# A change to a kernel

A Trainium2 kernel in raw Bass. Each change is traced through the code before it is run; then its result is given, and at the end why.

## The inputs

From the reference program:

~~~python
D_MODEL = 1024
BATCH = 1
SEQ = 128
DEPTH = 1
DEC_BATCH = 1
DEC_SEQ = 512
PAST_LEN = 128
GRID_W = 64
EPS = 1e-6
D_A = D_MODEL // 4
NH_A = 4
HD_A = D_A // NH_A
CHUNK = 128
D_B = D_MODEL // 2
HD_B = 64
NH_B = D_B // HD_B
NA_WIN_R = 8
NA_WIN_C = 16
ATTN_SCALE = HD_B ** -0.5
D_C = D_MODEL - D_A - D_B
SSM_CH = 16
SSM_G = D_C // SSM_CH
SSM_P = 64
DT_MIN = 0.001
DT_MAX = 0.1
D_IN = 2 * D_A + 3 * D_B + D_C
IN_SPLITS = (2 * D_A, 2 * D_A + D_B, 2 * D_A + 2 * D_B, 2 * D_A + 3 * D_B)
N_EXPERTS = 64
TOP_K = 8
N_EXP_GROUPS = 8
TOPK_GROUPS = 4
D_EXPERT = 256
D_SHARED = 256
ROUTE_SCALE = 2.5
MOE_BLOCK = 128
kernel_name = 'hybrid_prefix_diffusion_step'
~~~

The reference program's inputs, by name, type and shape:

~~~text
x_prompt: float32 [1, 128, 1024]
x_sample: float32 [1, 512, 1024]
cache_k: float32 [1, 1, 128, 8, 64]
cache_v: float32 [1, 1, 128, 8, 64]
state_ssm_re: float32 [1, 1, 2, 16, 64]
state_ssm_im: float32 [1, 1, 2, 16, 64]
c: float32 [1, 1024]
c_ctx: float32 [1024]
g_pre_mix: float32 [1, 1024]
g_post_mix: float32 [1, 1024]
g_pre_ffn: float32 [1, 1024]
g_post_ffn: float32 [1, 1024]
w_ada: float32 [1, 1024, 6144]
b_ada: float32 [1, 6144]
w_in: float32 [1, 1024, 2304]
w_out: float32 [1, 1024, 1024]
sgu_g: float32 [1, 256]
w_sp: float32 [1, 4, 128, 128]
b_sp: float32 [1, 4, 128]
rpb: float32 [1, 8, 15, 31]
ssm_a_re: float32 [1, 2, 16, 64]
ssm_a_im: float32 [1, 2, 16, 64]
ssm_log_dt: float32 [1, 2, 16]
ssm_b_re: float32 [1, 2, 16, 64, 16]
ssm_b_im: float32 [1, 2, 16, 64, 16]
ssm_c_re: float32 [1, 2, 16, 16, 64]
ssm_c_im: float32 [1, 2, 16, 16, 64]
ssm_d: float32 [1, 256]
w_glu: float32 [1, 256, 256]
b_glu: float32 [1, 256]
w_router: float32 [1, 1024, 64]
b_router: float32 [1, 64]
w_e_gate: float32 [1, 64, 1024, 256]
w_e_up: float32 [1, 64, 1024, 256]
w_e_down: float32 [1, 64, 256, 1024]
w_s_gate: float32 [1, 1024, 256]
w_s_up: float32 [1, 1024, 256]
w_s_down: float32 [1, 256, 1024]
~~~

## The kernel

This version passes the check below. Parts that the changes do not touch are left out, as marked.

~~~python
from contextlib import ExitStack
import numpy as np
import concourse.bass as bass
from concourse import mybir
F32 = mybir.dt.float32
BF16 = mybir.dt.bfloat16
I32 = mybir.dt.int32
ALU = mybir.AluOpType
ACT = mybir.ActivationFunctionType
AX = mybir.AxisListType
P = 128
D = 1024
KD = D // P
LAT, CTX = 512, 128
TOK = LAT + CTX
NT = TOK // P
CTX_T = NT - 1
D_A, D_B, D_C = 256, 512, 256
# ... lines 19 to 22 left out
WIN = 16
QC = P // GR
KC = 32
KC0 = [0, 8, 24, 32]
KEYS = GR * KC
KIND = [0, 1, 1, 2]
SHIFT = 16
BW = SHIFT + KC
# ... lines 31 to 35 left out
SL = CL + 1 + CC + 1
NR = SL - 1
NE, TOPK, NG, TOPG = 64, 8, 8, 4
# ... lines 39 to 61 left out
class Chain:
    def __init__(self, sem):
        self.sem, self.n = sem, 0
# ... lines 65 to 67 left out
    def __call__(self, ins):
        self.n += 1
        ins.then_inc(self.sem, 1)
        self.eng.wait_ge(self.sem, self.n)
def project(nc, k, a):
    bank, ring, hT, ident = k.bank, k.ring, k.hT, k.ident
    scope = ExitStack()
    sem = k.scoped_sem(scope)
    sb = k.scoped(scope)
    X = k.mixed_flat.rearrange("p (t n) -> p t n", t=NT)
# ... lines 78 to 84 left out
    ss, rms, rstd = (sb(n, [P, NT]) for n in ("ss", "rms", "rstd"))
# ... lines 86 to 109 left out
    junk = A[:, 2048:2048 + D]
# ... lines 111 to 149 left out
    at = {job: n for n, job in enumerate(jobs)}
# ... lines 151 to 153 left out
    before = {what: [w for w, z in loads if z == slot and use_of[w] == use_of[what] - 1] for what, slot in loads}
# ... lines 155 to 158 left out
    block = scope.enter_context(nc.Block())
    @block.sync
    def _(sp):
        for v, c in enumerate((a["c_ctx"].rearrange("(p k) -> p k", k=KD), a["c"][0].rearrange("(p k) -> p k", k=KD))):
# ... lines 163 to 170 left out
        for t in range(NT):
            sp.dma_start(X[:, t, :], x_src[t]).then_inc(x_in[t], 16)
        load("ada", 0)
        load("ada", 1)
        sp.dma_start(bT[:, :, :], a["b_ada"][0][0:2 * D].rearrange("(g p k) -> p g k", g=2, k=KD)).then_inc(bT_in, 16)
# ... lines 176 to 179 left out
        n_in = 0
        def s5_load(dst, src):
            nonlocal n_in
            n_in += 1
            sp.dma_start(dst, src).then_inc(s5_in, 16)
        for i, prm in enumerate((a["ssm_a_re"], a["ssm_a_im"])):
# ... lines 186 to 190 left out
        for tile, pair in ((bre_im, (a["ssm_b_re"], a["ssm_b_im"])), (bim_re, (a["ssm_b_im"], a["ssm_b_re"]))):
            for h, prm in enumerate(pair):
                s5_load(tile[:, h * NS * CH:(h + 1) * NS * CH], prm[0].rearrange("d g p c -> (d g) (p c)"))
        for i, (top, low) in enumerate(((a["ssm_c_re"], a["ssm_c_im"]), (a["ssm_c_im"], a["ssm_c_re"]))):
            for h, prm in enumerate((top, low)):
# ... lines 196 to 199 left out
        assert n_in == NS5
# ... lines 201 to 245 left out
    def _(pool):
        pl = k.pool_chain.on(pool)
        pool.memset(cS[:, :, :], 0.0).then_inc(cs_zero, 1)
        pl(pool.memset(ident[:, :], 0.0))
        pl(pool.affine_select(out=ident[:, :], in_=ident[:, :], compare_op=ALU.not_equal, fill=1.0,
# ... lines 251 to 275 left out
        def fetch(c):
            part = slice(512 * c, 512 * c + 512)
            pool.dma_start(brow[:, c % 2, :], a["b_ada"][0][part].partition_broadcast(2)).then_inc(row_in[c % 2], 16)
            if c // 2 in group_gain:
                half = slice((c % 2) * 512, (c % 2) * 512 + 512)
                pool.dma_start(grow[:, c % 2, :], group_gain[c // 2][0][half].partition_broadcast(2)).then_inc(row_in[c % 2], 16)
# ... lines 282 to 302 left out
    def _(act):
# ... lines 304 to 317 left out
        for t in range(NT):
# ... lines 319 to 321 left out
            act.activation(junk, X[:, t, :], ACT.Square, accum_out=ss[:, t:t + 1]).then_inc(sq_done, 1)
        act.wait_ge(sq_done, NT)
        act.activation(rms[:, :], ss[:, :], ACT.Sqrt, bias=k.eps[:, :], scale=1.0 / D).then_inc(rms_done, 1)
        for n, (kind, i) in enumerate(jobs):
# ... lines 326 to 352 left out
            elif kind in "qk":
                j, part = i
                dst = k.qT if kind == "q" else k.kT
                tok = slice(0, LAT) if part == 0 else slice(LAT, TOK)
# ... lines 357 to 365 left out
            elif kind == "v":
# ... lines 367 to 370 left out
                dst = vt[i % 2] if i < CTX_T else k.vctx
                act.activation(dst[:, :], src[:, :], ACT.Copy).then_inc(acc_taken, 1)
                act.wait_ge(acc_taken, n + 1)
                to = k.vD[i * P:(i + 1) * P, :] if i < CTX_T else k.outs["new_v"][0, 0].rearrange("s h d -> s (h d)")
# ... lines 375 to 382 left out
    def _(dve):
# ... lines 384 to 386 left out
        v(dve.reciprocal(rstd[:, :], rms[:, :]))
        for t in range(NT):
            ts(X[:, t, :], X[:, t, :], rstd[:, t:t + 1], None, ALU.mult).then_inc(xn_ready, 1)
        dve.wait_ge(mt_ready, 4)
        dve.wait_ge(bT_in, 32)
        both = [P, 2, KD, 2]
# ... lines 393 to 396 left out
        for vec, tok in ((1, slice(0, LAT)), (0, slice(LAT, TOK))):
# ... lines 398 to 407 left out
        early, late = (bank[z][:, lo:lo + n * GD].rearrange("p (c g) -> p g c", g=GD) for z, lo, n in b2_at)
# ... lines 409 to 423 left out
        for i, dst in enumerate((C1, C2)):
# ... lines 425 to 480 left out
        def matrix(powers_r, powers_i, m1, m2, op):
            for d in range(2):
                g = slice(d * G, (d + 1) * G)
                w = slice(d * G * P, (d + 1) * G * P)
# ... lines 485 to 493 left out
        for g in range(G):
            last = tt(Dg[:, g, :], dB[:, g * CH:(g + 1) * CH], ident[0:CH, 0:CH], ALU.mult)
# ... lines 496 to 509 left out
        for _ in range(3):
# ... lines 511 to 517 left out
        while n <= CL:
# ... lines 519 to 534 left out
        gate = slice(D_A, 2 * D_A)
        dve.wait_ge(acc_taken, at[("pa", NT - 1)] + 1)
        for t in range(NT):
            last = dve.bn_stats(stats[:, t, :], k.z[:, t, gate])
# ... lines 539 to 546 left out
        half = WIN // 2
        ts(m1, dd, float(half), None, ALU.is_lt)
        v(ts(m2, jj[:, :], float(WIN), None, ALU.is_lt))
        v(tt(m1, m1, m2, ALU.max))
        v(ts(m2, dd, float(-half), None, ALU.is_ge))
# ... lines 552 to 555 left out
        ts(m1, dd, float(half), None, ALU.is_ge)
        v(ts(m2, jj[:, :], float(WIN), None, ALU.is_ge))
        v(tt(m1, m1, m2, ALU.max))
        v(ts(m2, dd, float(WIN + half), None, ALU.is_lt))
# ... lines 560 to 563 left out
        for t in range(NT):
            last = ts(k.z[:, t, gate], k.z[:, t, gate], mv[:, t, 0:1], grstd[:, t:t + 1], ALU.subtract, ALU.mult)
        v(last)
        dve.wait_ge(s5_in, 16 * NS5)
        tt(k.z[:, :, gate], k.z[:, :, gate], k.sgu_b[:, :].unsqueeze(1).to_broadcast([P, NT, D_A]),
# ... lines 569 to 576 left out
    def _(pe):
# ... lines 578 to 583 left out
        def end(ins):
            nonlocal n_job
            ins.then_inc(acc_ready, 1)
# ... lines 587 to 590 left out
        def ada(c):
# ... lines 592 to 597 left out
            end(last)
        def turned_sum(c):
            pe.wait_ge(acc_taken, at[("ada", c)] + 1)
            g, lane = c // 2, slice(64 * (c % 2), 64 * (c % 2) + 64)
# ... lines 602 to 605 left out
        def mod(c):
            pe.wait_ge(acc_taken, at[("ada", c)] + 1)
            end(pe.matmul(begin("mod", c)[0:2, :], lhsT=sel4[:, :], rhs=pt[c % 2][:, :], start=True, stop=True))
# ... lines 609 to 611 left out
        for t in range(NT):
            pe.wait_ge(xn_ready, t + 1)
            for h in range(2):
                out = begin("xT", (t, h))
                for kk in range(4):
                    last = pe.transpose(out[:, kk * P:(kk + 1) * P], X[:, t, 4 * h + kk:D:KD], ident[:, :])
                end(last)
# ... lines 619 to 626 left out
        for t in range(NT):
            if t == 2:
                pe.wait_ge(s5_in, 16 * NS5)
                for i in range(2):
                    pe.transpose(bank[5][:, i * GD:(i + 1) * GD], aa[:, i, :], ident[0:GD, 0:GD])
                pe.transpose(bank[5][:, 2 * GD:3 * GD], h0s[:, :], ident[0:GD, 0:GD]).then_inc(s5_t, 1)
                for c in range(CH):
                    pe.transpose(bank[3][:, c * GD:(c + 1) * GD], bre_im[:, c:2 * NS * CH:CH], ident[0:GD, 0:GD])
                for c in range(CH):
                    z, lo, _ = b2_at[c >= B2_EARLY]
                    col = lo + (c if c < B2_EARLY else c - B2_EARLY) * GD
                    last = pe.transpose(bank[z][:, col:col + GD], bim_re[:, c:2 * NS * CH:CH], ident[0:GD, 0:GD])
                last.then_inc(b_t, 1)
                for i, out in enumerate((bank[6], bank[4])):
                    for q in range(4):
                        last = pe.transpose(out[:, q * P:(q + 1) * P], cc[i][:, q, :], ident[:, :])
                last.then_inc(c_t, 1)
            out = begin("pa", t)
            for kk in range(KD):
                if t in (0, CTX_T):
# ... lines 647 to 649 left out
            end(last)
# ... lines 651 to 657 left out
        def s5_kernels():
            pe.wait_ge(X_ready, 1)
            for n in range(GD // 4):
                if n >= 2:
                    pe.wait_ge(XT_taken, n - 1)
                for g in range(4):
                    last = pe.transpose(bank[3 + n % 2][:, g * P:(g + 1) * P], A[:, (4 * n + g) * P:(4 * n + g + 1) * P],
                                        ident[:, :])
                last.then_inc(XT_t, 1)
            pe.wait_ge(XT_taken, GD // 4)
            for g in range(G):
                col = slice(g * CH, (g + 1) * CH)
# ... lines 670 to 675 left out
        def columns(what, w, js):
            for j in js:
                for part, (lo, n) in enumerate(((0, LAT), (LAT, CTX))):
                    out = begin(what, (j, part))
                    for kk in range(KD):
                        last = pe.matmul(out[:, 0:n], lhsT=w[:, kk, j * P:(j + 1) * P], rhs=hT[:, kk, lo:lo + n],
                                         start=(kk == 0), stop=(kk == KD - 1))
                    end(last)
        def channels(w, s2):
# ... lines 685 to 689 left out
            end(last)
# ... lines 691 to 715 left out
        for j in range(4):
            last = pe.transpose(out[:, j * P:(j + 1) * P], k.kT[:, j, LAT:TOK], ident[:, :])
        end(last)
        for h in range(NH_A):
            last = pe.transpose(bank[7][:, h * P:(h + 1) * P], k.wsp[:, h, :], ident[:, :])
        last.then_inc(wsp_t, 1)
        w = weights("in", 3)
        for t in range(NT):
# ... lines 724 to 727 left out
            end(last)
# ... lines 729 to 739 left out
def attend(nc, k, a):
    bank, psum, ident = k.bank, k.psum, k.ident
    scope = ExitStack()
    sem = k.scoped_sem(scope)
    sb = k.scoped(scope)
    NKEY = KEYS + P
# ... lines 746 to 760 left out
    lanes = [slice(0, HD), slice(HD, P)]
    block = scope.enter_context(nc.Block())
    def keys(u):
        return P if units[u][1] is None else NKEY
    def both(u):
        return psum[:, 2 * (u % 2):2 * (u % 2) + 2, 0:keys(u)]
# ... lines 767 to 769 left out
    def _(sp):
        sp.dma_start(cks[:, :], a["cache_k"][0, 0].rearrange("l h d -> l (h d)")).then_inc(cache_in, 16)
        sp.dma_start(cvs[:, :], a["cache_v"][0, 0].rearrange("l h d -> l (h d)")).then_inc(cache_in, 16)
        for m in range(3):
            sp.dma_start(k.ring[MAT_RING[m]][:, :], k.matD[m]).then_inc(k.mats_in, 16)
        for s in range(Q):
            sp.dma_start(k.near[s * CH:(s + 1) * CH, :, :].rearrange("p g (t c) -> p g t c", c=CH),
                         k.lagD[:, :, Q - 1 - s:2 * Q - 1 - s, :]).then_inc(k.near_in, 16)
    @block.gpsimd
    def _(pool):
        for hp in range(NH // 2):
            if hp >= 2:
                pool.wait_ge(bias_used, 4 * (hp - 1))
            for x in range(2):
                rows = skew[:, 2 * hp + x, :].rearrange("p (r j) -> p r j", j=BW)
                for kind, off in enumerate((SHIFT, SHIFT - QC // 2, SHIFT - QC)):
                    ins = pool.tensor_tensor(bias[hp % 2][:, x, kind, :].rearrange("p (r j) -> p r j", j=KC),
                                             rows[:, :, off:off + KC],
                                             k.maskA[:, kind, :].unsqueeze(1).to_broadcast([P, GR, KC]), ALU.add)
            ins.then_inc(bias_ready, 1)
    @block.scalar
    def _(act):
        act.wait_ge(ck_t, 1)
        act.activation(ckT[:, :, :], bank[7].rearrange("p (h n) -> p h n", h=4), ACT.Copy).then_inc(ck_taken, 1)
        def exps(u):
            act.wait_ge(max_ready, u + 1)
            if u >= 2:
                act.wait_ge(t_ready, u - 1)
            for x in range(2):
                last = act.activation(prob[u % 2][:, x, 0:keys(u)], both(u)[:, x, :], ACT.Exp, bias=nmax[:, u % 2, x:x + 1],
                                      accum_out=psum_[:, u % 2, x:x + 1])
            last.then_inc(exp_ready, 1)
        def transposed(u):
            act.wait_ge(t_ready, u + 1)
            if u >= 2:
                act.wait_ge(o_ready, u - 1)
            act.activation(pT[u % 2][:, :, 0:keys(u)], psum[:, 4:6, 0:keys(u)], ACT.Copy).then_inc(pT_ready, 1)
        def gated(n):
            act.wait_ge(ya_t, n + 1)
            if n < 2:
                act.activation(k.mixedT[:, n, 0:LAT], bank[n], ACT.Copy).then_inc(ya_taken, 1)
            else:
                act.activation(k.mixedT[:, 0:2, LAT:TOK], bank[0][:, 0:2 * P].rearrange("p (c n) -> p c n", c=2),
                               ACT.Copy).then_inc(ya_taken, 1)
        exps(0)
        for u in range(NU):
            if u + 1 < NU:
                exps(u + 1)
            if u == NU - 1:
                gated(0)
                gated(1)
            transposed(u)
        gated(2)
    @block.vector
    def _(dve):
        v = k.dve_chain.on(dve)
        tt, cp = dve.tensor_tensor, dve.tensor_copy
        def top(u):
            hp, t = units[u]
            dve.wait_ge(s_ready, u + 1)
            s = both(u)
            if t is not None:
                dve.wait_ge(bias_ready, hp + 1)
                tt(s[:, :, 0:KEYS], s[:, :, 0:KEYS], bias[hp % 2][:, :, KIND[t], :], ALU.add).then_inc(bias_used, 1)
                dve.wait_ge(bias_used, 4 * hp + t + 1)
            dve.tensor_reduce(nmax[:, u % 2, :], s, axis=AX.X, op=ALU.max, negate=True).then_inc(max_ready, 1)
        def norm(u):
            dve.wait_ge(exp_ready, u + 1)
            v(dve.reciprocal(pinv[:, u % 2, :], psum_[:, u % 2, :]))
            p = prob[u % 2][:, :, 0:keys(u)]
            tt(p, p, pinv[:, u % 2, :].unsqueeze(2).to_broadcast([P, 2, keys(u)]), ALU.mult).then_inc(prob_ready, 1)
        def out(u):
            hp, t = units[u]
            dve.wait_ge(o_ready, u + 1)
            dst = k.mixedT[:, 2 + hp, :]
            dst = dst[:, LAT:TOK] if t is None else query_columns(dst[:, 0:LAT], t)
            src = bank[6 + u % 2][:, 0:P]
            cp(dst, src if t is None else src.rearrange("p (r c) -> p r c", c=QC)).then_inc(o_taken, 1)
        top(0)
        top(1)
        for u in range(NU):
            norm(u)
            if u + 2 < NU:
                top(u + 2)
            if u >= 2:
                out(u - 2)
        out(NU - 2)
        out(NU - 1)
    @block.tensor
    def _(pe):
        def scores(u):
# ... lines 861 to 864 left out
            spans = [(0, P)] if t is None else [(0, KEYS), (KEYS, NKEY)]
            for n, (lo, hi) in enumerate(spans):
                for x, lane in enumerate(lanes):
# ... lines 868 to 874 left out
                    last = pe.matmul(s[:, x, lo:hi], lhsT=q, rhs=kk, start=True, stop=True)
            last.then_inc(s_ready, 1)
        def turn(u):
# ... lines 878 to 880 left out
            for x in range(2):
                for n in range(keys(u) // P):
                    last = pe.transpose(bank[4 + x][:, n * P:(n + 1) * P], prob[u % 2][:, x, n * P:(n + 1) * P], ident[:, :])
            last.then_inc(t_ready, 1)
        def values(u):
# ... lines 886 to 892 left out
            for n, val in enumerate(vals):
                for x, lane in enumerate(lanes):
# ... lines 895 to 897 left out
        def gated(n):
            if n < 2:
                for t in range(4):
                    last = pe.transpose(bank[n][:, t * P:(t + 1) * P], k.z[:, t, n * P:(n + 1) * P], ident[:, :])
            else:
                for c in range(2):
                    last = pe.transpose(bank[0][:, c * P:(c + 1) * P], k.z[:, CTX_T, c * P:(c + 1) * P], ident[:, :])
# ... lines 905 to 908 left out
        for j in range(4):
            last = pe.transpose(bank[7][:, j * P:(j + 1) * P], cks[:, j * P:(j + 1) * P], ident[:, :])
        last.then_inc(ck_t, 1)
        pe.wait_ge(ck_taken, 1)
        for u in range(NU):
            if u + 2 < NU:
                scores(u + 2)
            if u == NU - 1:
                gated(0)
                gated(1)
# ... lines 919 to 922 left out
        gated(2)
# ... lines 924 to 926 left out
def scan(nc, k, a):
    bank, ident, ring = k.bank, k.ident, k.ring
    scope = ExitStack()
    sem = k.scoped_sem(scope)
    sb = k.scoped(scope)
# ... lines 932 to 951 left out
    block = scope.enter_context(nc.Block())
    DIRS = (1, 0)
    NM = 8
    def groups(m):
        d, n = DIRS[m // 4], m % 4
        return slice(d * G + 4 * n, d * G + 4 * n + 4)
    @block.sync
    def _(sp):
        sp.dma_start(cosT[:, :, :], k.rotD[0].rearrange("p (g i) -> p g i", i=SL)).then_inc(rot_in, 16)
        sp.dma_start(sinT[:, :, :], k.rotD[1].rearrange("p (g i) -> p g i", i=SL)).then_inc(rot_in, 16)
        sp.dma_start(wg[:, :, :], a["w_glu"][0].rearrange("(i p) n -> p i n", p=P)).then_inc(glu_in, 16)
        sp.dma_start(bg[:, :], a["b_glu"][0].rearrange("(o p) -> p o", p=P), allow_slow_non_contiguous=True).then_inc(glu_in, 16)
        w_out = a["w_out"][0].rearrange("(k p) n -> p k n", p=P)
        sp.dma_start(ring[0][:, :].rearrange("p (k n) -> p k n", k=KD), w_out[:, :, 0:512]).then_inc(k.wout_in[0], 16)
        sp.wait_ge(V_ready, NM)
        sp.dma_start(ring[3][:, :].rearrange("p (k n) -> p k n", k=KD), w_out[:, :, 512:1024]).then_inc(k.wout_in[1], 16)
        for n, d in enumerate(DIRS):
            sp.wait_ge(st_ready, n + 1)
            for part, dst in enumerate((k.outs["new_re"], k.outs["new_im"])):
                sp.dma_start(dst[0, 0, d], st[:, d, part, :]).then_inc(st_out, 16)
        sp.wait_ge(st_out, 64)
    @block.gpsimd
    def _(pool):
        for z in (Uf, Ub):
            pool.memset(z[:, :, 0:1], 0.0)
            last = pool.memset(z[:, :, CL + 1:CL + 2], 0.0)
        last.then_inc(u_zero, 1)
# ... lines 979 to 981 left out
    def _(act):
        act.wait_ge(u_zero, 1)
        for n, (z, g0, m) in enumerate(halves):
# ... lines 985 to 1018 left out
    def _(dve):
# ... lines 1020 to 1023 left out
        for lo, n in ((1, CL), (CL + 2, CC)):
            cp(decay[:, :, lo:lo + n], k.decay8[:, :].unsqueeze(2).to_broadcast([P, GD, n]))
# ... lines 1026 to 1032 left out
        for m in range(NM):
            i, n, gd, b = m // 4, m % 4, groups(m), 2 * (m % 2)
            dve.wait_ge(V_ready, m + 1)
            V, W = (bank[b + j][:, 0:4 * SL].rearrange("p (g i) -> p g i", i=SL) for j in range(2))
            out, other, h = vin[m % 2], turned[m % 2], H[m % 2]
            tt(out[:, :, :], V, cosT[:, gd, :], ALU.mult)
            tt(other[:, :, :], W, sinT[:, gd, :], ALU.mult).then_inc(V_taken, 1)
# ... lines 1040 to 1058 left out
    def _(pe):
        def channels(n):
# ... lines 1061 to 1063 left out
            for g in range(m):
                chan = k.pc[0:NC, g0 + g, :, :].rearrange("p s c -> p (s c)")
                out = bank[6 + n % 2][:, g * NC:(g + 1) * NC]
                if z == 0:
                    last = pe.transpose(out, chan, ident[0:NC, 0:NC])
# ... lines 1069 to 1071 left out
        def inputs(m):
# ... lines 1073 to 1078 left out
            for g in range(4):
                gd, u = d * G + 4 * n + g, src[:, 4 * n + g, :]
                col = slice(g * SL, (g + 1) * SL)
# ... lines 1082 to 1085 left out
        def outputs(m):
# ... lines 1087 to 1098 left out
            for g in range(4):
                gg = 4 * n + g
                gd, o = d * G + gg, out[0:NR, g * P:(g + 1) * P]
                w = slice(gd * P, (gd + 1) * P)
# ... lines 1103 to 1105 left out
        def end_states(i):
            if i:
                pe.wait_ge(st_ready, 1)
            for j, z in enumerate((cH[i], sH[i])):
                last = pe.transpose(bank[6][0:G, j * P:(j + 1) * P], z[:, :, SL - 1], ident[:, :])
            last.then_inc(fin_t, 1)
        def turn_back(n):
# ... lines 1113 to 1115 left out
            for t in range(4):
                last = pe.transpose(bank[n % 2][:, t * NR:(t + 1) * NR], y2[0:NR, t4 + t, h * P:(h + 1) * P],
                                    ident[0:NR, 0:NR])
# ... lines 1119 to 1152 left out
        for o in range(2):
            for i in range(2):
                pe.wait_ge(yT_taken, 2 * i + 2)
                for j, (lo, n) in enumerate(((0, LAT), (LAT, CTX))):
                    if o == 1 and i == 0 and j == 0:
                        pe.wait_ge(st_ready, 2)
                    last = pe.matmul(bank[2 + 4 * o + j][:, 0:n], lhsT=wg[:, i, o * P:(o + 1) * P], rhs=yT[:, i, lo:lo + n],
# ... lines 1160 to 1163 left out
def route(nc, k, a, scope, block):
    sem, bank, ident, ring, hT = k.sem, k.bank, k.ident, k.ring, k.hT
    sb = k.scoped(scope)
    gate_b, scale_b = k.gates
    shift_b = sb("shift2_b", [P, D])
    tmp = sb("tmp", [P, D])
    h2 = [sb(f"h2_{i}", [P, D]) for i in range(2)]
    ss, ssum, rms, rstd = (sb(n, [P, NT, 2]) for n in ("ss2", "ssum2", "rms2", "rstd2"))
# ... lines 1172 to 1197 left out
    after, word = sb("after", [P, NE]), sb("word", [P, U])
# ... lines 1199 to 1204 left out
        sem(n) for n in ("mix_ready", "mix_sq", "mix_sum", "mix_rms", "x1_ready", "x1_sq", "x1_rms"))
# ... lines 1206 to 1208 left out
        sem(n) for n in ("score_ready", "iotas4", "selb_ready", "pos_ready", "word_ready", "table_t"))
    sort_ready, sorted_ready, fresh_ready = sem("sort_ready"), sem("sorted_ready"), sem("fresh_ready")
    gu_ready, silu_ready, hid_ready, hid_t, hidT_ready, dn_ready, dn_taken = (
        sem(n) for n in ("sgu_ready", "ssilu_ready", "shid_ready", "shid_t", "shidT_ready", "sdn_ready", "sdn_taken"))
# ... lines 1213 to 1217 left out
    def _(sp):
        for tile, g in ((gate_b, 2), (shift_b, 3), (scale_b, 4)):
            sp.dma_start(tile[:, :], k.modD[1, g].partition_broadcast(P)).then_inc(b_in, 16)
        for t in range(NT):
            sp.dma_start(k.x1[:, t, :], x_src[t]).then_inc(x_in, 16)
        sp.dma_start(wr[:, :, :], a["w_router"][0].rearrange("(p k) e -> p k e", k=KD)).then_inc(wr_in, 16)
        sp.dma_start(br[:, :], a["b_router"][0].partition_broadcast(P)).then_inc(wr_in, 16)
        sp.dma_start(ring[2][:, 0:KD * F], a["w_s_gate"][0].rearrange("(p k) f -> p (k f)", k=KD)).then_inc(ws_in, 16)
        sp.dma_start(ring[2][:, KD * F:2 * KD * F], a["w_s_up"][0].rearrange("(p k) f -> p (k f)", k=KD)).then_inc(ws_in, 16)
        sp.dma_start(k.dn[2][:, :], a["w_s_down"][0].rearrange("(p k) n -> p (k n)", k=2)).then_inc(wsd_in, 16)
        load_gu(sp, k, a, 1, 1)
        load_down(sp, k, a, 1, 1)
        sp.wait_ge(mix_ready, NT)
        load_gu(sp, k, a, 0, 0)
        load_down(sp, k, a, 0, 0)
        load_gu(sp, k, a, 2, 2)
        load_down(sp, k, a, 2, 2)
    @block.gpsimd
    def _(pool):
# ... lines 1237 to 1263 left out
        iota(k.half[:, :], [[0, 1]], OFF, 0)
        pl(iota(k.slots[:, :], [[1, (MAXB + 1) * SB]], 0, 0))
        pl(pool.memset(k.half[SB:P, :], float(OFF + 1)))
        iota(k.ids[:, :, 0], [[2 * P, NT]], -OFF, 0)
        iota(k.ids[:, :, 1], [[0, NT]], 0, 2)
        iota(k.ids[:, :, 3], [[2 * TOPK * P, NT]], -OFF, 0)
        iota(k.ids[:, :, 4], [[0, NT]], 0, 2 * TOPK).then_inc(iotas, 1)
        for t in range(NT):
            if t == CTX_T:
                pool.wait_ge(h2_ready, CTX_T)
# ... lines 1274 to 1281 left out
    def shared_out(act, t):
# ... lines 1283 to 1287 left out
        for h in range(2):
            act.activation(k.accs[:, t, h * 512:(h + 1) * 512], bank[4 + h][:, :], ACT.Copy).then_inc(dn_taken, 1)
    @block.scalar
    def _(act):
        for t in range(NT):
            act.wait_ge(mix_ready, t + 1)
            for h in range(2):
                act.activation(tmp[:, h * 512:(h + 1) * 512], bank[2 * (t % 2) + h][:, :], ACT.Square,
                               accum_out=ss[:, t, h:h + 1]).then_inc(mix_sq, 1)
            act.wait_ge(mix_sum, t + 1)
            act.activation(rms[:, t, 0:1], ssum[:, t, 0:1], ACT.Sqrt, bias=k.eps[:, :], scale=1.0 / D).then_inc(mix_rms, 1)
            act.wait_ge(x1_ready, t + 1)
            act.activation(tmp[:, :], k.x1[:, t, :], ACT.Square, accum_out=ss2[:, t:t + 1]).then_inc(x1_sq, 1)
            act.wait_ge(x1_sq, t + 1)
            act.activation(rms[:, t, 1:2], ss2[:, t:t + 1], ACT.Sqrt, bias=k.eps[:, :], scale=1.0 / D).then_inc(x1_rms, 1)
            act.wait_ge(h2_t, t + 1)
            for h in range(2):
                act.activation(hT[:, 4 * h:4 * h + 4, t * P:(t + 1) * P],
                               bank[4 + h][:, :].rearrange("p (k n) -> p k n", k=4), ACT.Copy).then_inc(h2_taken, 1)
        act.wait_ge(logit_ready, NT)
        act.activation(scores[:, :, :], bank[6][:, 0:NT * NE].rearrange("p (t e) -> p t e", e=NE),
                       ACT.Sigmoid).then_inc(score_ready, 1)
        for t in range(NT):
            act.wait_ge(gu_ready, t + 1)
            if t:
                act.wait_ge(hid_ready, t)
            act.activation(sgate, bank[t % 2][:, 0:F], ACT.Silu).then_inc(silu_ready, 1)
            if t:
                shared_out(act, t - 1)
        shared_out(act, NT - 1)
    @block.vector
    def _(dve):
# ... lines 1320 to 1323 left out
        for t in range(NT):
            if t == CTX_T:
                dve.wait_ge(ctx_b, 48)
            x = k.x1[:, t, :]
            dve.wait_ge(mix_sq, 2 * t + 2)
            tt(ssum[:, t, 0:1], ss[:, t, 0:1], ss[:, t, 1:2], ALU.add).then_inc(mix_sum, 1)
            dve.wait_ge(mix_rms, t + 1)
            v(dve.reciprocal(rstd[:, t, 0:1], rms[:, t, 0:1]))
            for h in range(2):
                half = slice(h * 512, (h + 1) * 512)
                last = stt(tmp[:, half], bank[2 * (t % 2) + h][:, :], rstd[:, t, 0:1], gate_b[:, half], ALU.mult, ALU.mult)
# ... lines 1335 to 1337 left out
            v(dve.reciprocal(rstd[:, t, 1:2], rms[:, t, 1:2]))
# ... lines 1339 to 1342 left out
            v(stt(spread, x.rearrange("p (q k) -> p q k", k=KD), rstd[:, t, 1:2],
# ... lines 1344 to 1366 left out
        v(dve.tensor_reduce(rank[:, :, :], cmp1[:, :, :, :], axis=AX.X, op=ALU.add))
# ... lines 1368 to 1381 left out
        v(dve.tensor_reduce(wsum[:, :], wts[:, :, :], axis=AX.X, op=ALU.add))
# ... lines 1383 to 1392 left out
        v(dve.tensor_reduce(rank_e[:, :], above[:, :], axis=AX.X, op=ALU.add))
# ... lines 1394 to 1406 left out
        dve.tensor_reduce(longest[:, :], fin[:, :], axis=AX.X, op=ALU.max)
# ... lines 1408 to 1416 left out
        v(dve.tensor_reduce(word[:, :], live[:, :].rearrange("p (u n) -> p u n", u=U), axis=AX.X, op=ALU.add))
# ... lines 1418 to 1436 left out
    def _(pe):
# ... lines 1438 to 1447 left out
        def turn(t):
# ... lines 1449 to 1451 left out
            for kk in range(KD):
                last = pe.transpose(bank[4 + kk // 4][:, (kk % 4) * P:(kk % 4 + 1) * P], h2[t % 2][:, kk * P:(kk + 1) * P], ident[:, :])
# ... lines 1454 to 1481 left out
        def rest(t):
# ... lines 1483 to 1485 left out
            for kk in range(2):
                last = pe.transpose(bank[2][:, kk * P:(kk + 1) * P], hid[t % 2][:, kk:F:2], ident[:, :])
# ... lines 1488 to 1513 left out
        def table():
            pe.wait_ge(word_ready, 1)
            for u in range(U):
                last = pe.transpose(bank[3][0:1, u * P:(u + 1) * P], word[:, u:u + 1], ident[:, :])
# ... lines 1518 to 1532 left out
def load_gu(sp, k, a, e, u):
    for h, w in enumerate((a["w_e_gate"][0], a["w_e_up"][0])):
        dst = k.ring[RING[u]][:, h * KD * F:(h + 1) * KD * F]
        if isinstance(e, int):
            ins = sp.dma_start(dst, w[e].rearrange("(p k) n -> p (k n)", k=KD))
        else:
            ins = sp.dma_start(dst, w[bass.ds(e, 1)].rearrange("o (p k) n -> p (o k n)", k=KD), cond=e > 0)
        ins.then_inc(k.gu_in[u], 16)
def load_down(sp, k, a, e, u):
    w, dst = a["w_e_down"][0], k.dn[RING[u]].rearrange("p (k n) -> p k n", k=2)
    if isinstance(e, int):
        ins = sp.dma_start(dst, w[e].rearrange("(k p) n -> p k n", k=2))
    else:
        ins = sp.dma_start(dst, w[bass.ds(e, 1)].rearrange("o (k p) n -> p (o k) n", k=2), cond=e > 0)
    ins.then_inc(k.dn_in[u], 16)
def experts(nc, k, a, scope, block):
    sem, bank, ident = k.sem, k.bank, k.ident
    sb = k.scoped(scope)
# ... lines 1551 to 1565 left out
        sem(n) for n in ("hot_ready", "ids_ready", "found_ready", "toks_ready", "late_ready"))
# ... lines 1567 to 1569 left out
        sem(n) for n in ("gu_ready", "silu_ready", "hid_ready", "hid_t", "hidT_ready"))
# ... lines 1571 to 1573 left out
    def look(eng, field, it, u, top):
        at = slice(u * P + it, u * P + it + 1) if isinstance(it, int) else bass.ds(it + u * P, 1)
# ... lines 1576 to 1578 left out
    def first(it):
# ... lines 1580 to 1591 left out
    def _(sp):
        sp.wait_ge(k.shared_up, NT)
        load_gu(sp, k, a, 3, 3)
        sp.wait_ge(k.shared_down, NT)
        load_down(sp, k, a, 3, 3)
        sp.wait_ge(k.table_ready, 1)
        def next_gate_up(it, u):
            e = look(sp, 2, it, u, NE - 1)
            sp.wait_ge(gu_ready, it * U + u + 1)
            load_gu(sp, k, a, e, u)
        def next_down(it, u):
            e = look(sp, 2, it, u, NE - 1)
            sp.wait_ge(dn_ready, it * U + u + 1)
            load_down(sp, k, a, e, u)
        middle = rounds(sp)
        for u in range(U):
            next_gate_up(0, u)
            if u:
                next_down(0, u - 1)
        with sp.Fori(1, middle + 1) as it:
            for u in range(U):
                next_gate_up(it, u)
                next_down(*((it, u - 1) if u else (it - 1, U - 1)))
        next_down(middle, U - 1)
        for i, vec in enumerate((1, 0)):
            sp.dma_start(k.gates[i][:, :], k.modD[vec, 5].partition_broadcast(P)).then_inc(k.gate_in, 16)
        for u in range(U):
            sp.wait_ge(k.gu_in[u], middle * 32 + 64)
            sp.sem_inc(waited, 1)
            sp.wait_ge(k.dn_in[u], middle * 16 + 32)
            sp.sem_inc(waited, 1)
    @block.gpsimd
    def _(pool):
        def gather(it, u):
            i = it * U + u
            pool.wait_ge(toks_ready, i + 1)
            if not first(it):
                pool.wait_ge(xg_t, i - U + 1)
            pool.sem_inc(waited, 1)
            pool.indirect_dma_start(out=xg[u], out_offset=None, in_=k.h2D, bounds_check=2 * TOK - 1, oob_is_err=False,
                                    in_offset=bass.IndirectOffsetOnAxis(ap=toks[u][:, 0:1], axis=0)).then_inc(gathered[u], 16)
        for u in range(U):
            gather(0, u)
        pool.wait_ge(k.table_ready, 1)
        gather(1, 0)
        def body(it, u, final=False):
            if not final:
                gather(*ahead(it, u, U + 1))
            pool.wait_ge(yo_ready, it * U + u + 1)
            pool.wait_ge(late_ready, it * U + u + 1)
            pool.sem_inc(waited, 1)
            pool.indirect_dma_start(out=k.yD, out_offset=bass.IndirectOffsetOnAxis(ap=dest[u][:, 0:1], axis=0),
                                    in_=yo[u], in_offset=None, bounds_check=2 * TOPK * TOK - 1,
                                    oob_is_err=False).then_inc(added[u], 16)
        n = every_round(pool, body)
        for u in range(U):
            pool.wait_ge(added[u], n * 16)
            pool.sem_inc(waited, 1)
        pool.wait_ge(gathered[0], n * 16 + 16)
        pool.sem_inc(waited, 1)
    @block.scalar
    def _(act):
        def turned(it, u):
            act.wait_ge(xg_t, it * U + u + 1)
            act.activation(xT[u % 2], bank[2][:, :], ACT.Copy).then_inc(xT_ready, 1)
        act.wait_ge(k.shared_out, 2 * NT)
        turned(0, 0)
        turned(0, 1)
        act.wait_ge(k.table_ready, 1)
        def body(it, u, final=False):
            i, par = it * U + u, u % 2
            act.wait_ge(gu_ready, i + 1)
            act.activation(sgate[par], bank[par][:, 0:FH], ACT.Silu).then_inc(silu_ready, 1)
            if not (final and u + 2 >= U):
                turned(*ahead(it, u, 2))
            act.wait_ge(late_ready, i + 1)
            act.wait_ge(dn_ready, i + 1)
            act.activation(yo[u], bank[4 + par][:, :], ACT.Copy, scale=gain[u][:, :]).then_inc(yo_ready, 1)
        every_round(act, body)
    @block.vector
    def _(dve):
        def onehot(it, u):
            i, par = it * U + u, u % 2
            e, b = look(dve, 0, it, u, NE - 1), look(dve, 1, it, u, SB * MAXB)
            if not (first(it) and u < 2):
# ... lines 1677 to 1682 left out
        def tokens(it, u):
# ... lines 1684 to 1686 left out
            dve.tensor_reduce(f[:, :], bank[6][:, 0:9].rearrange("p (x n) -> p x n", n=3), axis=AX.X, op=ALU.add).then_inc(found_ready, 1)
            dve.wait_ge(found_ready, i + 1)
            dve.tensor_scalar(toks[u][:, :], f[:, 0:1], k.half[:, :], None, ALU.add)
            dve.tensor_copy(kept[u][:, :], f[:, 1:3]).then_inc(toks_ready, 1)
        def late(it, u):
            i = it * U + u
            dve.wait_ge(toks_ready, i + 1)
            if not first(it):
                dve.wait_ge(added[u], it * 16)
            dve.tensor_scalar(dest[u][:, :], kept[u][:, 0:1], k.half[:, :], None, ALU.add)
# ... lines 1697 to 1725 left out
        every_round(dve, body)
    @block.tensor
    def _(pe):
        def ids(it, u):
            i, par = it * U + u, u % 2
            pe.wait_ge(hot_ready, i + 1)
            if not (first(it) and u == 0):
                pe.wait_ge(toks_ready, i)
            for t in range(NT):
                for h in range(2):
                    last = pe.matmul(bank[6][h * SB:(h + 1) * SB, 0:9], lhsT=hot[par][:, t, :], rhs=info[par][:, t, :],
                                     start=(t == 0), stop=(t == NT - 1))
            last.then_inc(ids_ready, 1)
        def turn(it, u):
            i = it * U + u
            pe.wait_ge(gathered[u], it * 16 + 16)
            if not (first(it) and u == 0):
                pe.wait_ge(xT_ready, i)
            for j in range(4):
                last = pe.transpose(bank[2][:, j * P:(j + 1) * P], xg[u][:, j * P:(j + 1) * P], ident[:, :])
            last.then_inc(xg_t, 1)
        def gate_up(it, u):
            i, par = it * U + u, u % 2
            pe.wait_ge(k.gu_in[u], it * 32 + 32)
            pe.wait_ge(xT_ready, i + 1)
            if not (first(it) and u < 2):
                pe.wait_ge(hid_ready, i - 1)
            w = k.ring[RING[u]].rearrange("p (x k f) -> p k x f", x=2, k=KD)
            for kk in range(KD):
                lhsT = xT[par][:, (kk % 4) * P + (kk // 4) * SB:(kk % 4) * P + (kk // 4 + 1) * SB]
                for h in range(2):
                    last = pe.matmul(bank[par][h * SB:(h + 1) * SB, 0:F].rearrange("p (x f) -> p x f", x=2), lhsT=lhsT,
                                     rhs=w[:, kk, :, h * FH:(h + 1) * FH],
                                     start=(kk == 0), stop=(kk == KD - 1))
            last.then_inc(gu_ready, 1)
        def body(it, u, final=False):
            i, par = it * U + u, u % 2
            if not (final and u + 1 >= U):
                gate_up(*ahead(it, u, 1))
            pe.wait_ge(hid_ready, i + 1)
            pe.sem_inc(waited, 1)
            pe.transpose(bank[7][:, 0:P], hid[par], ident[:, :]).then_inc(hid_t, 1)
            if not (final and u + 2 >= U):
                turn(*ahead(it, u, 2))
            if not final:
                ids(*ahead(it, u, U + 1))
            pe.wait_ge(k.dn_in[u], it * 16 + 16)
            pe.wait_ge(hidT_ready, i + 1)
            if not (first(it) and u < 2):
                pe.wait_ge(yo_ready, i - 1)
            down = k.dn[RING[u]]
            for kk in range(2):
                for h in range(2):
                    last = pe.matmul(bank[4 + par][h * SB:(h + 1) * SB, :], lhsT=hidT[par][:, kk, :],
                                     rhs=down[:, kk * D + h * 512:kk * D + (h + 1) * 512], start=(kk == 0), stop=(kk == 1))
            last.then_inc(dn_ready, 1)
        ids(0, 0)
        k.rest(NT - 2)
        ids(0, 1)
        k.rest(NT - 1)
        turn(0, 0)
        ids(0, 2)
        gate_up(0, 0)
        turn(0, 1)
        ids(0, 3)
        ids(1, 0)
        pe.wait_ge(k.table_ready, 1)
        every_round(pe, body)
def combine(nc, k, a):
    scope = ExitStack()
    sb = k.scoped(scope)
    gate = k.gates
    bank, ident = k.bank, k.ident
    rings = k.rings[:, :, :].rearrange("p u n -> p (u n)")
# ... lines 1800 to 1826 stand in the diff
    def _(pe):
# ... lines 1828 to 1839 stand in the diff
        for t in range(NT):
# ... lines 1841 to 1850 stand in the diff
    def _(dve):
# ... lines 1852 to 1885 stand in the diff
         "sgu_g", "w_sp", "b_sp", "rpb", "ssm_a_re", "ssm_a_im", "ssm_log_dt", "ssm_b_re", "ssm_b_im",
         "ssm_c_re", "ssm_c_im", "ssm_d", "w_glu", "b_glu", "w_router", "b_router",
         "w_e_gate", "w_e_up", "w_e_down", "w_s_gate", "w_s_up", "w_s_down"]
OUTS = [("y_p", (1, CTX, D)), ("y_s", (1, LAT, D)), ("new_k", (1, 1, CTX, NH, HD)), ("new_v", (1, 1, CTX, NH, HD)),
        ("new_re", (1, 1, 2, G, NS)), ("new_im", (1, 1, 2, G, NS))]
def build(nc, ins, outs):
    ctx = ExitStack()
    with ctx:
        def sem(name):
            return ctx.enter_context(nc.semaphore(name))
        def scoped(stack):
            def sb(name, shape, dt=F32):
                return stack.enter_context(nc.sbuf_tensor(name, shape, dt))
            return sb
        def dram(name, shape):
            return nc.dram_tensor(name, shape, F32, kind="Internal").ap()
        k = Shared()
        k.outs = outs
        k.sem, k.scoped = sem, scoped
        local = []
        def scoped_sem(stack):
            def new(name):
                s = stack.enter_context(nc.semaphore(name))
                local.append(s.num)
                return s
            return new
        def clear_sems():
            nums = sorted(local)
            assert nums == list(range(nums[0], nums[-1] + 1))
            with nc.Block() as block:
                @block.sync
                def _(sp):
                    sp.sem_clear(range(nums[0], nums[-1] + 1))
            local.clear()
        k.scoped_sem, k.clear_sems = scoped_sem, clear_sems
        k.psum = ctx.enter_context(nc.psum_tensor("banks", [P, 8, 512], F32))
        k.bank = [k.psum[:, i, :] for i in range(8)]
        k.modD = dram("modD", [2, 6, D])
        k.vD = dram("vD", [LAT, D_B])
        k.lagD = dram("lagD", [CH, G, 2 * Q - 1, CH])
        k.matD = dram("matD", [3, P, GD * P])
        k.rotD = dram("rotD", [2, P, GD * SL])
        k.skewD = dram("skewD", [QC, NH, 15, BW])
        k.h2D = dram("h2D", [2 * TOK, 512])
        k.yD = dram("yD", [2 * TOPK * TOK, 512])
        k.pool_chain, k.act_chain, k.dve_chain = (Chain(sem(n)) for n in ("pool_chain", "act_chain", "dve_chain"))
        k.consts = sem("consts")
        k.mats_in, k.near_in, k.skew_in, k.v_in = sem("mats_in"), sem("near_in"), sem("skew_in"), sem("v_in")
        k.wout_in = [sem(f"wout_in{i}") for i in range(2)]
        k.gu_in = [sem(f"gu_in{i}") for i in range(U)]
        k.dn_in = [sem(f"dn_in{i}") for i in range(U)]
        soft = ["rpb_in", "skew_out"] + [f"{n}{i}" for n in ("row_in", "mod_stored") for i in range(2)]
        k.soft = {name: sem(name) for name in soft}
        k.gate_in, k.out_sent = sem("gate_in"), sem("out_sent")
        sb = scoped(ctx)
        k.ident, k.flip, k.flip80, k.eps = sb("ident", [P, P]), sb("flip", [P, NR]), sb("flip80", [P, NC]), sb("eps", [P, 1])
        k.h0, k.decay8 = sb("h0", [P, GD]), sb("decay8", [P, GD])
        k.hT = sb("hT", [P, KD, TOK])
        k.near = k.hT[:, :, :].rearrange("p k n -> p (k n)")[:, 3 * TOK:3 * TOK + G * P].rearrange("p (g n) -> p g n", g=G)
        k.rings = sb("rings", [P, U, 2 * KD * F])
        k.ring = [k.rings[:, i, :] for i in range(U)]
        k.Vw = k.ring[0].rearrange("p (t h d) -> p t h d", t=4, h=2)
        k.mixedT = sb("mixedT", [P, KD, TOK])
        k.mixed_flat = k.mixedT[:, :, :].rearrange("p k n -> p (k n)")
        k.accs = k.mixed_flat.rearrange("p (t n) -> p t n", t=NT)
        early = ExitStack()
        sb = scoped(early)
        k.pc = sb("pc", [P, G, Q, CH])
        mid = ExitStack()
        sb = scoped(mid)
        k.z = sb("z", [P, NT, 2 * D_A])
        k.qT, k.kT = sb("qT", [P, 4, TOK]), sb("kT", [P, 4, TOK])
        k.vctx = sb("vctx", [P, D_B])
        k.sgu_b, k.wsp = sb("sgu_b", [P, D_A]), sb("wsp", [P, NH_A, P])
        k.maskA, k.skew = sb("maskA", [P, 3, KC]), sb("skew", [P, NH, GR * BW])
        a = ins
# ... lines 1962 to 1966 left out
        sb = scoped(ctx)
        k.x1 = sb("x1", [P, NT, D])
        k.downs = sb("downs", [P, U, 2 * D])
        k.dn = [k.downs[:, i, :] for i in range(U)]
        k.gates = [sb(f"gates{i}", [P, D]) for i in range(2)]
# ... lines 1972 to 1975 left out
        k.half = sb("half", [P, 1])
        moe = ExitStack()
        block = moe.enter_context(nc.Block())
# ... lines 1979 to 1982 left out
def kernel(**inputs):
# ... lines 1984 to 1987 left out
    ins = {n: nc.dram_tensor(n, x.shape, mybir.dt.from_np(x.dtype), kind="ExternalInput").ap() for n, x in arrays.items()}
    outs = {n: nc.dram_tensor(n, shape, F32, kind="ExternalOutput").ap() for n, shape in OUTS}
    build(nc, ins, outs)
    result = run_bass_kernel_spmd(nc, [arrays], core_ids=[0]).results[0]
    return tuple(result[n] for n, _ in OUTS)
~~~

## The check

Each version is built for the chip and then run in the instruction-level simulator with its race detector on. The run must end, and the outputs must be finite and agree with the reference within bounds. A version can fail by a data race, a semaphore race, a deadlock, NaN or inf, wrong values, a read of memory that it has not written, or a refusal by the build. The simulator fills memory that was never written with NaN and refuses most reads of bytes that still belong to an earlier tile.

## Change 1, to the kernel above

~~~diff
--- before.py
+++ after.py
@@ -1800,27 +1800,33 @@
     W = TOPK * D
     stage = [rings[:, 0:W], rings[:, W:2 * W], k.downs[:, :, :].rearrange("p u n -> p (u n)")]
     NS_ = len(stage)
-    sums = [sb(f"sums{i}", [P, 512]) for i in range(2)]
-    sq = sb("sq", [P, 512])
+    DV = 384
+    DP = D - DV
+    sums = [sb(f"sums{i}", [P, DV]) for i in range(2)]
+    gated = [sb(f"gated{i}", [P, D]) for i in range(2)]
+    sq = sb("sq", [P, DP])
     ss, total, rms, rstd = sb("ss4", [P, NT, 2]), *(sb(n, [P, NT]) for n in ("total", "rms3", "rstd3"))
     gate_in, out_sent = k.gate_in, k.out_sent
-    parts_in = [[k.sem(f"parts_in{t}_{j}") for j in range(2)] for t in range(NT)]
-    summed, right_ready, left_ready, sums_sq, total_ready, rms_ready, scaled, out_v, out_p = (
-        k.sem(n) for n in ("summed", "right_ready", "left_ready", "sums_sq", "total_ready", "rms_ready", "scaled", "out_v", "out_p"))
+    pieces = [[(0, 4), (4, 8)]] * (NT - 1) + [[(0, 4), (4, 6), (6, 8)]]
+    parts_in = [[k.sem(f"parts_in{t}_{j}") for j in range(len(pieces[t]))] for t in range(NT)]
+    summed, right_ready, left_ready, sums_sq, total_ready, rms_ready, scaled, out_ready = (
+        k.sem(n) for n in ("summed", "right_ready", "left_ready", "sums_sq", "total_ready", "rms_ready", "scaled", "out_ready"))
     block = scope.enter_context(nc.Block())
     dst = [k.outs["y_s"][0][t * P:(t + 1) * P, :] for t in range(4)] + [k.outs["y_p"][0]]
     rows = k.yD.rearrange("(p r) n -> p (r n)", r=2 * TOPK)
+    def right(t):
+        return k.psum[:, 2 * (t % 2):2 * (t % 2) + 2, :].rearrange("p b n -> p (b n)")[:, 0:DP]
     @block.sync
     def _(sp):
         for t in range(NT):
             if t >= NS_:
                 sp.wait_ge(summed, t - NS_ + 1)
                 sp.wait_ge(right_ready, t - NS_ + 1)
-            for j in range(2):
-                half = slice(j * W // 2, (j + 1) * W // 2)
-                sp.dma_start(stage[t % NS_][:, half], rows[t * P:(t + 1) * P, half]).then_inc(parts_in[t][j], 16)
-        for t in range(NT):
-            sp.wait_ge(out_p if t % 2 else out_v, t // 2 + 1)
+            for j, (lo, hi) in enumerate(pieces[t]):
+                cols = slice(lo * D, hi * D)
+                sp.dma_start(stage[t % NS_][:, cols], rows[t * P:(t + 1) * P, cols]).then_inc(parts_in[t][j], 16)
+        for t in range(NT):
+            sp.wait_ge(out_ready, t + 1)
             sp.dma_start(dst[t], k.accs[:, t, :]).then_inc(out_sent, 16)
         sp.wait_ge(out_sent, 16 * NT)
     @block.tensor
@@ -1828,12 +1834,16 @@
         for t in range(NT):
             if t >= 2:
                 pe.wait_ge(scaled, t - 1)
-            pe.matmul(bank[t % 2][:, :], lhsT=ident[:, :], rhs=k.accs[:, t, 512:D], start=True, stop=False)
-            for j in range(TOPK):
-                if j % (TOPK // 2) == 0:
-                    pe.wait_ge(parts_in[t][j // (TOPK // 2)], 16)
-                last = pe.matmul(bank[t % 2][:, :], lhsT=ident[:, :], rhs=stage[t % NS_][:, j * D + 512:(j + 1) * D],
-                                 start=False, stop=(j == TOPK - 1))
+                pe.wait_ge(sums_sq, 2 * (t - 1))
+            spans = [(2 * (t % 2), DV, DV + 512), (2 * (t % 2) + 1, DV + 512, D)]
+            for b, lo, hi in spans:
+                pe.matmul(bank[b][:, 0:hi - lo], lhsT=ident[:, :], rhs=k.accs[:, t, lo:hi], start=True, stop=False)
+            for piece, (first, end) in enumerate(pieces[t]):
+                pe.wait_ge(parts_in[t][piece], 16)
+                for j in range(first, end):
+                    for b, lo, hi in spans:
+                        last = pe.matmul(bank[b][:, 0:hi - lo], lhsT=ident[:, :], rhs=stage[t % NS_][:, j * D + lo:j * D + hi],
+                                         start=False, stop=(j == TOPK - 1))
             last.then_inc(right_ready, 1)
     @block.scalar
     def _(act):
@@ -1841,10 +1851,10 @@
             act.wait_ge(left_ready, t + 1)
             if t:
                 act.wait_ge(sums_sq, 2 * t)
-            act.activation(sq[:, :], k.accs[:, t, 0:512], ACT.Square, accum_out=ss[:, t, 0:1]).then_inc(sums_sq, 1)
+            act.activation(sq[:, 0:DV], k.accs[:, t, 0:DV], ACT.Square, accum_out=ss[:, t, 0:1]).then_inc(sums_sq, 1)
             act.wait_ge(right_ready, t + 1)
             act.wait_ge(sums_sq, 2 * t + 1)
-            act.activation(sq[:, :], bank[t % 2][:, :], ACT.Square, accum_out=ss[:, t, 1:2]).then_inc(sums_sq, 1)
+            act.activation(sq[:, :], right(t), ACT.Square, accum_out=ss[:, t, 1:2]).then_inc(sums_sq, 1)
             act.wait_ge(total_ready, t + 1)
             act.activation(rms[:, t:t + 1], total[:, t:t + 1], ACT.Sqrt, bias=k.eps[:, :], scale=1.0 / D).then_inc(rms_ready, 1)
     @block.vector
@@ -1852,34 +1862,39 @@
         v = k.dve_chain.on(dve)
         dve.wait_ge(gate_in, 32)
         def left(t):
-            for j in range(2):
-                dve.wait_ge(parts_in[t][j], 16)
-            parts = stage[t % NS_].rearrange("p (j n) -> p n j", j=TOPK)[:, 0:512, :]
-            dve.tensor_reduce(sums[t % 2][:, :], parts, axis=AX.X, op=ALU.add).then_inc(summed, 1)
-            dve.wait_ge(summed, t + 1)
-            dve.tensor_tensor(k.accs[:, t, 0:512], k.accs[:, t, 0:512], sums[t % 2][:, :], ALU.add).then_inc(left_ready, 1)
+            acc = k.accs[:, t, 0:DV]
+            rows_of = stage[t % NS_].rearrange("p (j n) -> p n j", j=TOPK)
+            groups = pieces[t] if t in (0, NT - 1) else [(0, TOPK)]
+            n_in = 0
+            for first, end in groups:
+                while n_in < len(pieces[t]) and pieces[t][n_in][1] <= end:
+                    dve.wait_ge(parts_in[t][n_in], 16)
+                    n_in += 1
+                ins = dve.tensor_reduce(sums[t % 2][:, :], rows_of[:, 0:DV, first:end], axis=AX.X, op=ALU.add)
+                v(ins)
+                ins = dve.tensor_tensor(acc, acc, sums[t % 2][:, :], ALU.add)
+                if end < TOPK:
+                    v(ins)
+            ins.then_inc(left_ready, 1)
+            dve.wait_ge(left_ready, t + 1)
+            dve.tensor_tensor(gated[t % 2][:, 0:DV], acc, gate[t == CTX_T][:, 0:DV], ALU.mult).then_inc(summed, 1)
         def finish(t):
+            dve.wait_ge(right_ready, t + 1)
+            dve.tensor_tensor(gated[t % 2][:, DV:D], right(t), gate[t == CTX_T][:, DV:D], ALU.mult).then_inc(scaled, 1)
             dve.wait_ge(sums_sq, 2 * t + 2)
             dve.tensor_tensor(total[:, t:t + 1], ss[:, t, 0:1], ss[:, t, 1:2], ALU.add).then_inc(total_ready, 1)
             dve.wait_ge(rms_ready, t + 1)
             v(dve.reciprocal(rstd[:, t:t + 1], rms[:, t:t + 1]))
-            g = gate[t == CTX_T]
-            dve.scalar_tensor_tensor(k.accs[:, t, 0:512], k.accs[:, t, 0:512], rstd[:, t:t + 1], g[:, 0:512], ALU.mult, ALU.mult)
-            dve.scalar_tensor_tensor(k.accs[:, t, 512:D], bank[t % 2][:, :], rstd[:, t:t + 1], g[:, 512:D],
-                                     ALU.mult, ALU.mult).then_inc(scaled, 1)
-            if t % 2 == 0:
-                dve.wait_ge(scaled, t + 1)
-                dve.tensor_tensor(k.accs[:, t, :], k.accs[:, t, :], k.x1[:, t, :], ALU.add).then_inc(out_v, 1)
+            dve.wait_ge(scaled, t + 1)
+            dve.scalar_tensor_tensor(k.accs[:, t, :], gated[t % 2][:, :], rstd[:, t:t + 1], k.x1[:, t, :],
+                                     ALU.mult, ALU.add).then_inc(out_ready, 1)
         left(0)
         for t in range(NT):
-            if t + 1 < NT:
+            if t + 1 < NT - 1:
                 left(t + 1)
             finish(t)
-    @block.gpsimd
-    def _(pool):
-        for t in range(1, NT, 2):
-            pool.wait_ge(scaled, t + 1)
-            pool.tensor_tensor(k.accs[:, t, :], k.accs[:, t, :], k.x1[:, t, :], ALU.add).then_inc(out_p, 1)
+            if t + 1 == NT - 1:
+                left(t + 1)
     scope.close()
 NAMES = ["x_prompt", "x_sample", "cache_k", "cache_v", "state_ssm_re", "state_ssm_im", "c", "c_ctx",
          "g_pre_mix", "g_post_mix", "g_pre_ffn", "g_post_ffn", "w_ada", "b_ada", "w_in", "w_out",
~~~

### Trace

1. The hunks, in order.
 - Set-up: `DV` = 384, `DP` = 640. `sums` shrinks to [P, 384], `gated` (two of [P, 1024]) is new, and `sq` becomes [P, 640]. `pieces` gives two load pieces a tile and three for the last. `out_ready` replaces `out_v` and `out_p`. `right(t)` views 640 columns over two PSUM banks.
 - Sync: loads by piece; stores wait on `out_ready`.
 - Tensor: two banks per tile, an added wait on `sums_sq`, and accumulation by piece.
 - Scalar: squares of 384 and 640 columns.
 - Vector: reduction by groups, early gate products into `gated`, one final fused instruction, and a moved `left(NT - 1)`.
 - GpSimd: the block is removed.

2. Space and semaphores. The old buffers were 2 × 2048 + 2048 = 6144 bytes a partition. The new ones are 2 × 1536 + 2 × 4096 + 2560 = 13824, a growth of 7680. The full total cannot be formed from the printed allocations. `parts_in` grows from 10 to 11 and the named semaphores fall from 9 to 8, so the count stays at 19.

3. Loads. `W` is 8192. Pieces (0,4),(4,8) give columns 0:4096 and 4096:8192; tile 4 adds cuts at 4096, 6144 and 8192. Every column is loaded once, and each piece has its own semaphore waited at 16. For t = 3, slot 0 is reused after `summed` ≥ 1 and `right_ready` ≥ 1. `summed` comes from the gate product, issued after `v(ins)` has waited for the reduction of slot 0; `right_ready` comes from the last matmul. For t = 4, slot 1 needs 2 and 2. Both readers are covered.

4. PSUM geometry. For t = 0, `spans` is (bank 0, 384, 896) and (bank 1, 896, 1024): 512 and 128 columns. For t = 1 the banks are 2 and 3. The flattened view `[:, 0:DP]` takes 512 columns of the first bank and 128 of the second, exactly what is written. Each matmul stays within one bank. `start=True` occurs once per bank before its eight accumulations, so interleaving the two banks does not clear the other's bits. The first read follows `right_ready`, so nothing unwritten is read.

5. Is a bank pair overwritten too early? At t = 2 PE needs `scaled` ≥ 1 and `sums_sq` ≥ 2. The first is the DVE read for tile 0, the second the ACT read for tile 0. At t = 4 the values are 3 and 6, the completed reads of tile 2. Write after read is closed on both engines.

6. Do the two readers of one tile have an order between them? ACT executes `act.wait_ge(right_ready, t + 1)`, `act.wait_ge(sums_sq, 2 * t + 1)` and then `act.activation(sq[:, :], right(t), ...)`. DVE executes `dve.wait_ge(right_ready, t + 1)` and then `dve.tensor_tensor(gated[t % 2][:, DV:D], right(t), ...)`.
 For t = 0, both become eligible at `right_ready` = 1; ACT needs in addition only its own first square, `sums_sq` = 1. DVE waits for `sums_sq` ≥ 2 only after its PSUM read, and ACT waits for `scaled` nowhere. Neither read waits for the other, and both read banks 0 and 1 on all four quadrants.
 For t = 1 the same holds on banks 2 and 3, and for t = 4 on banks 0 and 1 again. The old code waited for `sums_sq` and `rms_ready` before its DVE bank read, so it was ordered after the ACT square. The change removes that order.
 Both accesses are reads, so no byte dependency exists. However, the Trainium skill's PSUM page states that two engines on the same bank and quadrant at once raise a collision, with ScalarE-read against VectorE-read measured explicitly, and that such reads mostly return wrong data. This is a bank conflict that nothing orders. Whether the detector counts a read pair is not shown by the code.

7. Do the moved loops deadlock? DVE order is left 0, left 1, finish 0, left 2, finish 1, left 3, finish 2, finish 3, left 4, finish 4. Left 3 needs the t = 3 load, which needs tile 0's `summed` and `right_ready`; both precede it. Finish 3 needs ACT's `sums_sq` = 8, which needs `left_ready` = 4 and `right_ready` = 4; left 3 is already issued, and beyond the t = 3 load PE t = 3 needs only `scaled` ≥ 2 and `sums_sq` ≥ 4. Left 4 is not needed by finish 3. No cycle appears.

8. Group loop. For t = 0, group (0,4) waits on piece 0, reduces four parts, adds, and chains with `v`; group (4,8) waits on piece 1 and does likewise, ending with `left_ready`. For t = 2 the single group (0,8) waits on both pieces. For t = 4 ends 4, 6 and 8 wait on pieces 0, 1 and 2 in turn. All eight parts enter once. Reusing `sums` within a tile follows the chain wait after the add.

9. Is `gated` overwritten while read? Left 2 writes `gated[0]` after finish 0 read it. Between them left 2 waits, through `v`, for its own later reduction on the same engine. The Trainium skill describes VectorE as a strict FIFO whose unheld successors may start early; this completion wait lies between the accesses. Left 3 has the same separation. Finish 4's right half follows finish 2's read with finish 3's waits between. Closed.

10. Final instruction. `rstd` is covered by `v`; `gated` by `scaled` and the earlier `left_ready`-ordered product. `accs` is read by PE before `right_ready` and by ACT before `sums_sq` = 2t + 2, both waited. The result is the gated row times `rstd` plus `x1`, the old arithmetic in another order. All inputs are SBUF, starting at partition 0. The gate products have at most one PSUM input.

11. Removed GpSimd block. It supplied only `out_p` for odd tiles. `out_ready` now reaches t + 1 for every tile and SP waits for exactly that, so no old wait remains.

12. Forecast. Loads, slot reuse, PSUM overwrite, arithmetic and progress all close. The one open place is step 6: ACT and DVE are released by the same event onto the same two banks. It is met at the first tile and recurs on all five. The documented collision makes a bank conflict the most likely first failure, with real doubt over whether the detector applies it to two reads.

Verdict before the run: it fails with a data race (chance of passing: 45 in 100).

### Result

The version failed with a data race.

~~~text
PsumBankConflict: PSUM bank conflict (core 0): DVE READ(banks) and the earlier Activation READ(banks) both use PSUM bank 0, partitions 0-31, and nothing orders them: the earlier instruction is Activation instruction #584 and engine DVE is only synchronized with Activation instructions through #582.
Prior Instruction I-6282 : ACT Activation wait:S[sums_sq]>=1 out=[dt.float32@sq_set:[[640, 128], [1, 640]], dt.float32@ss4_set+1:[[10, 128], [1, 1]]] in=[dt.float32@banks_set:[[4096, 128], [1, 640]], 0, 1, 0] func=ActivationFunctionType.Square  update:S[sums_sq]++1
Current Instruction I-6339 : DVE TensorTensor wait:S[right_ready]>=1 out=[dt.float32@gated0_set+384:[[1024, 128], [1, 640]]] in=[dt.float32@banks_set:[[4096, 128], [1, 640]], dt.float32@gates0_set+384:[[1024, 128], [1, 640]]] op=AluOpType.mult  update:S[scaled]++1
~~~

## Trying a fix

Step 6 found this: I-6282, the ACT square released by `sums_sq` ≥ 1, and I-6339, the DVE product released by `right_ready` ≥ 1, both read bank 0. The product must follow `sums_sq` ≥ 2t + 2; placed after `total_ready`, it leaves the square root free to overlap.

~~~diff
--- before.py
+++ after.py
@@ -1881,7 +1881,7 @@
         def finish(t):
             dve.wait_ge(right_ready, t + 1)
-            dve.tensor_tensor(gated[t % 2][:, DV:D], right(t), gate[t == CTX_T][:, DV:D], ALU.mult).then_inc(scaled, 1)
             dve.wait_ge(sums_sq, 2 * t + 2)
             dve.tensor_tensor(total[:, t:t + 1], ss[:, t, 0:1], ss[:, t, 1:2], ALU.add).then_inc(total_ready, 1)
+            dve.tensor_tensor(gated[t % 2][:, DV:D], right(t), gate[t == CTX_T][:, DV:D], ALU.mult).then_inc(scaled, 1)
             dve.wait_ge(rms_ready, t + 1)
             v(dve.reciprocal(rstd[:, t:t + 1], rms[:, t:t + 1]))
~~~

For every tile the DVE bank read now follows both ACT squares. The square root reads `total`, not PSUM, and ACT's next square uses the other bank pair. PE still waits for `scaled` before reuse, and ACT needs only `total_ready`, issued before the product, so no cycle arises. No space or semaphore is added. The remaining risk is a later hidden conflict involving `gated`, `sums` or the reordered loops, which the waits appear to cover. Chance of passing: 92 in 100.

The patched version passed the check.

The run confirms that ordering the two bank reads meets the check; the patched version was not run on a chip. The patch cures the fault and gives up the overlap of DVE's bank read with ACT's. Making ACT wait for `scaled` before its second square would also order them. In the forecast, "ACT's next square uses the other bank pair" is false: it reads `k.accs` in SBUF, and the square after it uses that pair.

## Why change 1 failed

Two engines may not be in one PSUM bank and quadrant at once, and two reads count. The message and the Trainium skill's PSUM page both give this rule. Before the change, `finish(t)` placed its bank read behind the waits on `sums_sq` and `rms_ready`. The page measured this pairing on trn2: error status 1004 and mostly wrong data when the reads overlap. The same version on a chip would be open to that error and to wrong data whenever the two reads overlap.

The trace in hindsight. Step 6 decided it, naming the two reads, their common release and the order that the old waits gave. The recount agrees with steps 2, 4 and 5: 6144 and 13824 bytes; 19 semaphores before and after; 512 plus 128 columns; `scaled` 1 and 3 with `sums_sq` 2 and 6. The result settles the doubt left in step 6, "Whether the detector counts a read pair": it does. The patched version keeps the layout, pieces and buffers of the other steps and meets no fault in them in the simulator. Step 2 left the full space total open because allocations are left out; the build accepted it. In step 3, tile 4 adds only the cut at 6144; 4096 is a cut on every tile and 8192 is the end of the row. In step 11, "It supplied only `out_p` for odd tiles" is false: the GpSimd block also added `k.x1` to `k.accs` for those tiles, work that the final `scalar_tensor_tensor` now does for every tile.

To carry over. When a change moves an engine's access to PSUM or drops a wait before it, check that a wait still orders it against every access by another engine to the same bank and quadrant, reads included, since two reads that nothing orders can also collide.
